# A change to a kernel

A Trainium2 kernel in Tile. Each change is traced through the code before it is run; then its result is given, and at the end why.

## The inputs

From the reference program:

~~~python
D_MODEL = 1024
BATCH = 1
SEQ = 512
DEPTH = 2
N_EVEN = (DEPTH + 1) // 2
N_ODD = DEPTH // 2
RMS_EPS = 1e-6
A_HEADS = 8
A_KV_HEADS = 2
A_HEAD_DIM = 64
A_WINDOW = 128
B_HEADS = 4
B_KEY_DIM = 64
B_VAL_DIM = 128
B_GATE_RANK = 16
B_GATE_TAU = 16.0
B_CHUNK = 64
C_HEADS = 8
C_HEAD_DIM = 128
C_BLOCK = 256
C_TOPK = 3
C_ROW_BLOCK = 128
REL_BUCKETS = 32
REL_MAX_DIST = 128
REL_HEADS = 8
MOE_GROUPS = 4
MOE_EXPERTS_PER_GROUP = 8
MOE_EXPERTS = MOE_GROUPS * MOE_EXPERTS_PER_GROUP
MOE_TOPK = 2
MOE_HIDDEN = 512
MOE_ROW_BLOCK = 128
EVEN_SPLITS = (A_HEADS * A_HEAD_DIM, A_KV_HEADS * A_HEAD_DIM, A_KV_HEADS * A_HEAD_DIM,
               B_HEADS * B_KEY_DIM, B_HEADS * B_KEY_DIM, B_HEADS * B_VAL_DIM,
               B_HEADS * B_VAL_DIM, B_GATE_RANK)
EVEN_IN = sum(EVEN_SPLITS)
EVEN_MIX = A_HEADS * A_HEAD_DIM + B_HEADS * B_VAL_DIM
ODD_MIX = C_HEADS * C_HEAD_DIM
kernel_name = 'hybrid_swa_gla_moba_hmoe_block'
_drawn_inputs = setup_inputs
def setup_inputs(seed: int = 0) -> dict:
    key = jax.random.key(seed)
    ks = iter(jax.random.split(key, 32))
    D = D_MODEL
    def nrm(shape, s):
        return jax.random.normal(next(ks), shape, jnp.float32) * s
    return {
        'x': nrm((BATCH, SEQ, D), 1.0),
        'c': nrm((BATCH, D), 1.0),
        'rel_bias': nrm((REL_BUCKETS, REL_HEADS), 0.5),
        'ada_w': nrm((DEPTH, D, 6 * D), 0.5 * D ** -0.5),
        'ada_b': nrm((DEPTH, 6 * D), 0.02),
        'norm1_w': 1.0 + nrm((DEPTH, D), 0.05),
        'norm2_w': 1.0 + nrm((DEPTH, D), 0.05),
        'even_w_in': nrm((N_EVEN, D, EVEN_IN), D ** -0.5),
        'even_w_out': nrm((N_EVEN, EVEN_MIX, D), EVEN_MIX ** -0.5),
        'a_q_norm': 1.0 + nrm((N_EVEN, A_HEAD_DIM), 0.05),
        'a_k_norm': 1.0 + nrm((N_EVEN, A_HEAD_DIM), 0.05),
        'a_sinks': nrm((N_EVEN, A_HEADS), 0.5),
        'b_gate_up': nrm((N_EVEN, B_GATE_RANK, B_HEADS * B_KEY_DIM), B_GATE_RANK ** -0.5),
        'b_gate_bias': nrm((N_EVEN, B_HEADS * B_KEY_DIM), 0.1),
        'b_out_norm': 1.0 + nrm((N_EVEN, B_VAL_DIM), 0.05),
        'odd_w_in': nrm((N_ODD, D, 3 * ODD_MIX), D ** -0.5),
        'odd_w_out': nrm((N_ODD, ODD_MIX, D), ODD_MIX ** -0.5),
        'c_q_norm': 1.0 + nrm((N_ODD, C_HEAD_DIM), 0.05),
        'c_k_norm': 1.0 + nrm((N_ODD, C_HEAD_DIM), 0.05),
        'moe_w_group': nrm((DEPTH, D, MOE_GROUPS), D ** -0.5),
        'moe_b_group': nrm((DEPTH, MOE_GROUPS), 0.01),
        'moe_w_expert': nrm((DEPTH, D, MOE_EXPERTS), D ** -0.5),
        'moe_b_expert': nrm((DEPTH, MOE_EXPERTS), 0.01),
        'moe_w1': nrm((DEPTH, MOE_EXPERTS, D, MOE_HIDDEN), D ** -0.5),
        'moe_w3': nrm((DEPTH, MOE_EXPERTS, D, MOE_HIDDEN), D ** -0.5),
        'moe_w2': nrm((DEPTH, MOE_EXPERTS, MOE_HIDDEN, D), MOE_HIDDEN ** -0.5),
    }
def setup_inputs(seed=0):
    import zlib
    import numpy as np
    out = dict(_drawn_inputs(seed))
    spreads = {}
    factors = {'a_q_norm': 8.0,
     'a_k_norm': 7.074,
     'a_sinks': 46.208,
     'b_gate_bias': 4.244,
     'b_out_norm': 4.119,
     'c_q_norm': 8.0,
     'c_k_norm': 8.0,
     'moe_b_group': 8.0,
     'moe_b_expert': 7.882}
    for name, (base, spread) in spreads.items():
        noise = np.random.default_rng([zlib.crc32(name.encode()), seed]).standard_normal(out[name].shape)
        drawn = base * np.exp(spread * noise) if base else spread * noise
        out[name] = jnp.asarray(drawn.astype(out[name].dtype))
    for name, factor in factors.items():
        out[name] = (out[name] * factor).astype(out[name].dtype)
    return out
~~~

## The kernel

This version passes the check below. Parts that the changes do not touch are left out, as marked.

~~~python
from contextlib import ExitStack
from collections import deque
import concourse.bass as bass
import concourse.tile as tile
from concourse import mybir
from concourse._compat import with_exitstack
F32 = mybir.dt.float32
F32R = mybir.dt.float32r
BF16 = mybir.dt.bfloat16
I32 = mybir.dt.int32
AF = mybir.ActivationFunctionType
OP = mybir.AluOpType
AX = mybir.AxisListType
DRAM = bass.MemoryType.DRAM
PSUM = bass.MemoryType.PSUM
P = 128
D = 1024
T = 512
KT = D // P
NT = T // P
E = 32
WIN = 64
HID = 512
NEG = -1.0e30
BIG = 4096.0
GSPLIT = 2
COMB = ((), (), (), (0,), (1,), (2,), (3,), (4,))
class Ring:
    def __init__(self, nc):
        self.nc = nc
        self.free = deque()
        self.pending = deque()
        self.loaded = {}
        self.where = {}
    def add(self, tiles, kind):
        for t in tiles:
            self.free.append((t, kind))
        self.pump()
    def drop(self, kind):
        self.free = deque(f for f in self.free if f[1] != kind)
        assert all(v[1] != kind for v in self.loaded.values())
    def push(self, key, fill, kinds="AB"):
        self.pending.append((key, fill, kinds))
    def pump(self):
        while self.pending:
            key, fill, kinds = self.pending[0]
            slot = next((f for f in self.free if f[1] in kinds), None)
            if slot is None:
                return
            self.free.remove(slot)
            self.pending.popleft()
            fill(slot[0])
            self.loaded[key] = slot
    def get(self, key):
        self.pump()
        return self.loaded[key][0]
    def done(self, key):
        self.free.append(self.loaded.pop(key))
        self.pump()
@with_exitstack
def tile_hybrid_block(ctx, tc, a, out, stop=None, dbg=None):
    nc = tc.nc
    V, S, G, PE, SP = nc.vector, nc.scalar, nc.gpsimd, nc.tensor, nc.sync
    def pool(stack, name, bufs=1, side="left", space=None):
        kw = dict(name=name, bufs=bufs)
        if space is not None:
            kw["space"] = space
        else:
            kw["side"] = side
            kw["reuse_waits"] = "tile"
        return stack.enter_context(tc.tile_pool(**kw))
# ... lines 72 to 75 left out
    cf = cst.tile([P, 544], F32, name="cf")
    ident, umat, slotrow, down32, jmat = cf[:, 0:128], cf[:, 128:256], cf[:, 256:384], cf[:, 384:416], cf[:, 416:544]
    x_t = cst.tile([P, NT, D], F32, name="x")
    ones = cst.tile([P, P], F32, name="ones")
    V.memset(ones, 1.0)
    onesb = cst.tile([P, P], BF16, name="onesb")
    V.memset(onesb, 1.0)
    trib = cst.tile([P, P], BF16, name="trib")
    sinkb = cst.tile([P, 8], F32, name="sinkb")
    farb = cst.tile([P, 8], F32, name="farb")
    wr = cst.tile([P, KT, 36], F32, name="wr")
    br = cst.tile([P, 36], F32, name="br")
    def load_small():
        G.dma_start(sinkb, a["a_sinks"][0:1, :].broadcast_to([P, 8]))
        G.dma_start(farb, a["rel_bias"][31:32, :].broadcast_to([P, 8]))
    def load_router(l):
        S.dma_start(wr[:, :, 0:4], a["moe_w_group"][l].rearrange("(k p) g -> p k g", p=P))
        S.dma_start(wr[:, :, 4:36], a["moe_w_expert"][l].rearrange("(k p) g -> p k g", p=P))
        S.dma_start(br[:, 0:4], a["moe_b_group"][l:l + 1, :].broadcast_to([P, 4]))
        S.dma_start(br[:, 4:36], a["moe_b_expert"][l:l + 1, :].broadcast_to([P, 32]))
    cols = cst.tile([P, 45], F32, name="cols")
    adabc = cst.tile([P, 96], F32, name="adabc")
    cond = cst.tile([P, KT], F32, name="cond")
    qk_e = cst.tile([P, 1], F32, name="qk_e")
    qk_o = cst.tile([P, 1], F32, name="qk_o")
    base = cst.tile([P, 1], F32, name="base")
    mcol = [[cst.tile([P, KT], F32, name=f"mc{l}_{j}") for j in range(4)] for l in range(2)]
    g2r = cst.tile([P, 512], F32, name="g2r")
    r2 = cst.tile([P, NT], F32, name="r2")
    lgt = cst.tile([P, NT, 36], F32, name="lgt")
    vbias = dram.tile([8, 768], F32, name="vbias")
    ring, aring = Ring(nc), Ring(nc)
    NA, NC, NB = 3, 2, 9
    slots_c = []
    def q_ada_cols(j, c):
        def fill(t):
            SP.dma_start(
                t.rearrange("p (k c) -> p k c", k=8),
                a["ada_w"][0, :, 1024 * j + 256 * c:1024 * j + 256 * c + 256].rearrange("(k p) c -> p k c", p=P))
        ring.push(("adac", j, c), fill, "CTA")
    ada = deque()
    def q_ada(l, j):
        for k in range(KT):
            def fill(t, k=k):
                SP.dma_start(t, a["ada_w"][l, 128 * k:128 * k + 128, 1024 * j:1024 * j + 1024])
            aring.push((l, j, k), fill, "C")
            ada.append((l, j, k))
    def q_cols(key, w, c0, n):
        kk = 2048 // n
        for i in range(KT // kk):
            def fill(t, i=i):
                SP.dma_start(
                    t.rearrange("p (k c) -> p k c", k=kk),
                    w[128 * kk * i:128 * kk * (i + 1), c0:c0 + n].rearrange("(k p) c -> p k c", p=P))
            yield (key, i), fill
    def q_wout(l):
        for i in range(4):
            def fill(t, i=i):
                tv = t.rearrange("p (k c) -> p k c", k=2)
                if l == 0 and i < 2:
                    w = a["even_w_out"][0]
                    for kv in range(2):
                        r = kv * 256 + 128 * i
                        SP.dma_start(tv[kv * 64:kv * 64 + 64, :, :],
                                     w[r:r + 128, :].rearrange("(k p) c -> p k c", p=64))
                else:
                    w = a["even_w_out"][0] if l == 0 else a["odd_w_out"][0]
                    SP.dma_start(tv, w[256 * i:256 * i + 256, :].rearrange("(k p) c -> p k c", p=P))
# ... lines 144 to 146 left out
            def fill(t, i=i):
                tv = t.rearrange("p (k m c) -> p k m c", k=2, m=2)
                for m, w in enumerate((a["moe_w1"], a["moe_w3"])):
                    SP.dma_start(tv[:, :, m, :],
                                 w[l, e, 256 * i:256 * i + 256, :].rearrange("(k p) c -> p k c", p=P))
            ring.push(("w13", l, e, i), fill, "ABC")
        for i in range(2):
            def fill(t, i=i):
                SP.dma_start(t.rearrange("p (k c) -> p k c", k=2),
                             a["moe_w2"][l, e, 256 * i:256 * i + 256, :].rearrange("(k p) c -> p k c", p=P))
            ring.push(("w2", l, e, i), fill, "ABC")
    def q_list(items):
        for it in items:
            ring.push(it[0], it[1], "A")
# ... lines 161 to 180 left out
    def rsqrt(sm, ss, n, inv, tag, out=None):
        v = sm.tile([P, n], F32, name=f"rv_{tag}")
        y = sm.tile([P, n], F32, name=f"ry_{tag}")
        t = sm.tile([P, n], F32, name=f"rt_{tag}")
        V.tensor_scalar(v, ss, inv, 1e-6, op0=OP.mult, op1=OP.add)
        S.activation(t, v, AF.Ln)
        S.activation(y, t, AF.Exp, scale=-0.5)
        V.scalar_tensor_tensor(t, y, -0.5, y, op0=OP.mult, op1=OP.mult)
        V.tensor_tensor(t, t, v, OP.mult)
        r = y if out is None else out
        V.scalar_tensor_tensor(r, t, 1.5, y, op0=OP.add, op1=OP.mult)
        return r
    acc_of, g1_of = {}, []
    def scale_col(l, j, m, k0, n):
        n0 = 8 + (0 if j == 1 else 16) + 8 * l + k0
        V.scalar_tensor_tensor(m, m, 1.0, cols[:, n0:n0 + n], op0=OP.add, op1=OP.mult)
    def ada_cols(tmp, ps, condb, quart, j, c):
        key = ("adac", j, c)
        w = ring.get(key).rearrange("p (k c) -> p k c", k=8)
        acc = tmp.tile([P, 256], F32, name="adac", bufs=2)
        if j == 1:
            p = ps.tile([P, 512], F32, name="pa")
# ... lines 203 to 212 left out
        p = ps.tile([P, 512], F32, name="pa")
# ... lines 214 to 219 left out
    def ada_step(tmp, ps, n=1):
        for _ in range(n):
# ... lines 222 to 226 left out
            if k == 0:
                rows = [tmp.tile([1, 512], F32, name="adarow", bufs=2) for _ in range(2 * (j in (2, 5)))]
                for h, row in enumerate(rows):
                    S.dma_start(row, a["ada_b"][lm:lm + 1, 1024 * j + 512 * h:1024 * j + 512 * h + 512])
                acc_of[lm, j] = tmp.tile([P, D], F32, name="adaacc"), rows
# ... lines 232 to 239 left out
            if j in (2, 5):
                p = None
                for h in range(2):
                    hs = slice(512 * h, 512 * h + 512)
                    if j == 2 or h == 0:
                        p = ps.tile([P, 512], F32, name="pa")
# ... lines 246 to 252 left out
            else:
                p = ps.tile([P, 512], F32, name="pa")
# ... lines 255 to 261 left out
    def transpose_to(ps, blocks, name="pa"):
        t = ps.tile([P, 512], F32, name=name)
        for i, b in enumerate(blocks):
            PE.transpose(t[:, 128 * i:128 * i + 128], b, ident)
        return t
    for l in range(2):
        s1, s2 = "left", "right"
        with ExitStack() as att:
            hp = pool(att, f"hT{l}", side=s2)
            hTh = hp.tile([P, KT, T], F32R, name=f"hTh{l}")
            hTl = hp.tile([P, KT, T], F32R, name=f"hTl{l}")
# ... lines 273 to 276 left out
            g1_of.append(com.tile([P, D], F32, name="g1"))
            def split_w(src, flat=True):
                hi = com.tile([P, 512], F32R, name="whi", bufs=2)
                lo = com.tile([P, 512], F32R, name="wlo", bufs=2)
                S.copy(hi, src)
                G.tensor_tensor(lo, src, hi.bitcast(F32), OP.subtract)
                return hi, lo
            def proj_tok(key, n_ada):
                banks = [ppP.tile([P, 512], F32, name="pp") for _ in range(NT)]
# ... lines 286 to 296 left out
            def proj_T(get, m, n_ada):
                bank = ppP.tile([P, 512], F32, name="pp")
                for q in range(2):
                    hi = com.tile([P, 4, 128], F32R, name="whi", bufs=2)
                    lo = com.tile([P, 4, 128], F32R, name="wlo", bufs=2)
# ... lines 302 to 311 left out
            def head_norm(src, nh, hd, dst):
                sq = com.tile([P, 512], F32, name="sq", bufs=2)
                S.activation(sq[:, 0:nh * hd], src, AF.Square)
                st = sm.tile([P, nh], F32, name=f"st{nh}")
                V.tensor_reduce(st, sq[:, 0:nh * hd].rearrange("p (h d) -> p h d", h=nh), axis=AX.X, op=OP.add)
                r = rsqrt(sm, st, nh, 1.0 / hd, f"h{nh}")
                V.tensor_tensor(dst, src.rearrange("p (h d) -> p h d", h=nh),
                                r.unsqueeze(2).broadcast_to([P, nh, hd]), OP.mult)
            def fetch_raw(bank):
                raw = com.tile([P, 512], F32, name="raw", bufs=2)
                S.copy(raw, bank)
                return raw
            if l == 0:
                per = pool(att, "per0", side=s1)
                oAh = per.tile([P, 4, T], F32R, name="oAh")
                oAl = per.tile([P, 4, T], F32R, name="oAl")
                vb = per.tile([P, NT, 512], F32, name="vb")
                kbT = per.tile([P, 2, T], F32, name="kbT")
                qbT = per.tile([P, 2, T], F32, name="qbT")
                kd = per.tile([P, NT, 256], F32, name="kd")
                dec = per.tile([P, 2, 8], F32, name="dec")
                wab = per.tile([P, KT, 16], F32, name="wab")
            else:
                qkp = pool(att, "qk1", side=s2)
                per = pool(att, "per1", side=s1)
                qg1 = qkp.tile([P, 4, T], F32, name="qg1")
                kg1 = qkp.tile([P, 4, T], F32, name="kg1")
                oA = [per.tile([P, 4, T], F32R, name=f"o{n}") for n in ("Ah", "Al")]
                strip1 = per.tile([P, 4, 256], F32, name="strip1")
            with ExitStack() as ln:
                tmp = pool(ln, f"lnt{l}", side=s1)
                if l == 0:
                    rowsb = tmp.tile([45, P], F32, name="rowsb")
                    SP.dma_start(rowsb, a["ROWS"])
                    SP.dma_start(cf, a["CF"][:, 0:544])
                    condb = tmp.tile([P, KT, 32], F32, name="condb")
                    quart = tmp.tile([P, 1], F32, name="quart")
                    S.dma_start(quart, a["CF"][:, 672:673])
                    adabr = tmp.tile([96, P], F32, name="adabr")
# ... lines 351 to 353 left out
                    slots_c += [wA.tile([P, 2048], F32, name=f"wC{i}") for i in range(NC)]
                    slots_a = [wA.tile([P, 2048], F32, name=f"wA{i}") for i in range(NA)]
                    ring.add(slots_c, "C")
                    ring.add([tmp.tile([P, 2048], F32, name=f"wT{i}") for i in range(2)], "T")
                    ring.add(slots_a, "A")
                    cf2 = tmp.tile([P, 128], F32, name="cf2")
                    G.dma_start(cf2, a["CF"][:, 544:672])
                    relb = tmp.tile([33, 8], F32, name="relb")
# ... lines 362 to 365 left out
                    p = ppA.tile([P, 512], F32, name="pa")
                    PE.transpose(p[:, 0:45], rowsb, ident[0:45, 0:45])
                    V.tensor_copy(cols, p[:, 0:45])
                    e8 = sm.tile([P, KT], F32, name="e8")
# ... lines 370 to 374 left out
                    p = ppA.tile([P, 512], F32, name="pa")
# ... lines 376 to 379 left out
                ss = sm.tile([P, NT], F32, name="ss")
                xn = tmp.tile([P, NT, D], F32, name="xn")
# ... lines 382 to 393 left out
                for k in range(KT):
# ... lines 395 to 398 left out
                    t = tmp.tile([P, T], F32, name="ht", bufs=2)
# ... lines 400 to 405 left out
                if l == 0:
                    for h in range(2):
                        hs = slice(384 * h, 384 * h + 384)
                        cb = com.tile([33, 512], F32, name="raw", bufs=2)
                        G.dma_start(cb[:, 0:384], a["CB"][:, hs])
                        p = ppA.tile([P, 512], F32, name="pa")
                        PE.matmul(p[0:8, 0:384], relb, cb[:, 0:384], start=True, stop=True)
                        vrow = com.tile([8, 512], F32, name="sq", bufs=2)
# ... lines 414 to 428 left out
            def add_out(banks, i, c2, eng):
                cs = slice(512 * c2, 512 * c2 + 512)
                yt = com.tile([P, 512], F32, name="sq", bufs=2)
                V.tensor_tensor(yt, banks, g1_of[l][:, cs], OP.mult)
                eng.tensor_tensor(x_t[:, i, cs], x_t[:, i, cs], yt, OP.add)
            def out_a(c2, oh, ol):
                banks = [ppP.tile([P, 512], F32, name="pp") for _ in range(NT)]
# ... lines 436 to 448 left out
            def split_wout():
                for k in range(4):
                    w = ring.get(("wo", l, 2 + k // 2)).rearrange("p (k c) -> p k c", k=2)[:, k % 2, :]
                    hi, lo = whf[:, 1024 * k:1024 * k + 1024], wlf[:, 1024 * k:1024 * k + 1024]
                    S.copy(hi, w)
                    G.tensor_tensor(lo, w, hi.bitcast(F32), OP.subtract)
                    if k % 2 == 1:
                        ring.done(("wo", l, 2 + k // 2))
            def out_b(i, oh, ol):
                ts = slice(128 * i, 128 * i + 128)
                banks = [ppP.tile([P, 512], F32, name="pp") for _ in range(2)]
                for c2 in range(2):
                    for k in range(4):
                        cs = slice(1024 * k + 512 * c2, 1024 * k + 512 * c2 + 512)
                        for o_, wf, st_, sp_ in ((oh, whf, k == 0, False), (oh, wlf, False, False),
                                                 (ol, whf, False, k == 3)):
                            PE.matmul(banks[c2], o_[:, k, ts], wf[:, cs], start=st_, stop=sp_)
                    add_out(banks[c2], i, c2, V)
            sc2, sh2 = mcol[l][2], mcol[l][3]
            def fold_router():
                t = com.tile([P, KT, 36], F32, name="sq", bufs=2)
                V.tensor_tensor(t, wr, sh2.unsqueeze(2).broadcast_to([P, KT, 36]), OP.mult)
                p = ppA.tile([P, 512], F32, name="pa")
                for k in range(KT):
                    PE.matmul(p[:, 0:36], ones, t[:, k, :], start=(k == 0), stop=(k == KT - 1))
                V.tensor_tensor(br, p[:, 0:36], br, OP.add)
                V.tensor_tensor(wr, wr, sc2.unsqueeze(2).broadcast_to([P, KT, 36]), OP.mult)
            def norm2(tmp, i):
                junk = tmp.tile([P, D], F32, name="xn2")
                ss = sm.tile([P, 1], F32, name="ss2")
# ... lines 479 to 481 left out
                for q in range(2):
                    t = com.tile([P, 4, 128], F32, name=("raw", ("stg", "pt")[l])[q], bufs=2 + l * q)
# ... lines 484 to 486 left out
                p = ppA.tile([P, 512], F32, name="pa")
# ... lines 488 to 490 left out
            def flip_strip(dst, kind, h0, hk):
                vba = vbias[:]
                S.dma_start(hk, bass.AP(tensor=vba.tensor, offset=vba.offset + 384 * kind + 768 * h0,
                                        ap=[[1, 128], [768, 2], [1, 256]]))
                p = ppA.tile([P, 512], F32, name="pa")
                PE.matmul(p, jmat, hk, start=True, stop=True)
                S.copy(dst, p.rearrange("p (h c) -> p h c", h=2))
            if l == 0:
                sq_ = ExitStack()
                per2 = pool(sq_, "swq", side=s1)
                qT = per2.tile([P, 4, T], F32, name="qT")
                kT = per2.tile([P, T], F32, name="kT")
                va = per2.tile([P, NT, 128], F32, name="va")
# ... lines 504 to 517 left out
                with ExitStack() as g1s:
                    gp = pool(g1s, "gla", side=s1)
                    guprow = gp.tile([17, 256], F32, name="guprow")
                    S.dma_start(guprow[0:16, :], a["b_gate_up"][0])
                    S.dma_start(guprow[16:17, :], a["b_gate_bias"][0:1, :])
                    abT = gp.tile([17, T], F32, name="abT")
                    V.memset(abT, 1.0)
                    la = gp.tile([P, NT, 256], F32, name="la")
                    eb = [gp.tile([P, T], F32, name=f"eb{q}") for q in range(2)]
                    kdT = gp.tile([P, 8, 64], F32, name="kdT")
                    b = proj_T(lambda q: wab[:, 4 * q:4 * q + 4, :], 16, 1)
                    V.tensor_copy(abT[0:16, :], b[0:16, :])
                    for i in range(NT):
                        p = ppA.tile([P, 512], F32, name="pa")
                        PE.matmul(p[:, 0:256], abT[:, 128 * i:128 * i + 128], guprow, start=True, stop=True)
                        az = com.tile([P, 512], F32, name="sq", bufs=2)[:, 0:256]
# ... lines 534 to 537 left out
                    for pr in range(2):
                        p = ppA.tile([P, 512], F32, name="pa")
# ... lines 540 to 552 left out
                for i in range(NT):
                    raw = fetch_raw(banks[i])
                    stg = com.tile([P, 4, 2, 64], F32, name="stg", bufs=2)
# ... lines 556 to 559 left out
                with ExitStack() as sw:
                    swp = pool(sw, "swa", side=s1)
                    strip = swp.tile([P, 8, 256], F32, name="strip")
                    for h0 in range(0, 8, 2):
                        hk = swp.tile([P, 2, 2, 256], F32, name="lg", bufs=3)
                        flip_strip(strip[:, h0:h0 + 2, :], 0, h0, hk[:, 0])
                    sink2 = sinkb.rearrange("p (v a b) -> p a v b", v=2, a=2)
                    def swa_a(g2, n):
                        k0 = 0 if n == 0 else 128
                        nk = 128 + k0
                        pk = [ppA.tile([P, 512], F32, name="pa") for _ in range(2)]
                        lg = swp.tile([P, 2, 2, 256], F32, name="lg", bufs=3)
                        m4 = sm.tile([P, 4], F32, name="m4")
                        den = sm.tile([P, 4], F32, name="den")
                        es = sm.tile([P, 4], F32, name="es")
# ... lines 575 to 603 left out
                    def swa_b(g2, n, lg):
                        nb = 1 if n == 0 else 2
                        pt = swp.tile([P, 2, 2, 256], F32, name="pt", bufs=2)
# ... lines 607 to 611 left out
                        po = ppA.tile([P, 512], F32, name="pa")
# ... lines 613 to 634 left out
                srb = gp.tile([P, 4, T], F32, name="srb")
                st = gp.tile([P, 8, 2, 128], F32, name="state")
# ... lines 637 to 640 left out
                for c in range(7):
                    i, r0 = c // 2, 64 * (c % 2)
                    p = ppA.tile([P, 512], F32, name="pa")
# ... lines 644 to 652 left out
                for hh in range(4):
                    def get(q, hh=hh):
                        return ring.get(("rb", q)).rearrange("p (k c) -> p k c", k=4)[:, :, 128 * hh:128 * hh + 128]
                    b = proj_T(get, 128, 1)
                    s1t = com.tile([P, 512], F32, name="sq", bufs=2)
# ... lines 658 to 664 left out
                oBh = op_.tile([P, 4, T], F32R, name="oBh")
                oBl = op_.tile([P, 4, T], F32R, name="oBl")
                at_of, stg_of = {}, {}
                def gla_a(i):
                    ts = slice(128 * i, 128 * i + 128)
                    at = at_of[i] = gp.tile([P, 4, 128], F32, name="at", bufs=2)
                    pa2 = [ppA.tile([P, 512], F32, name="pa") for _ in range(2)]
                    for hh in range(4):
                        pr, od = hh // 2, hh % 2
                        PE.matmul(pa2[od][:, 128 * pr:128 * pr + 128], kbT[64 * od:64 * od + 64, pr, ts],
                                  qbT[64 * od:64 * od + 64, pr, ts], start=True, stop=True)
                    for od in range(2):
                        V.tensor_tensor(at[:, od::2, :], pa2[od][:, 0:256].rearrange("p (h q) -> p h q", h=2),
                                        umat.unsqueeze(1).broadcast_to([P, 2, 128]), OP.mult)
                def gla_b(i):
                    at = at_of.pop(i)
                    stg = stg_of[i] = com.tile([P, 4, 128], F32, name="stg", bufs=2)
                    for od in range(2):
                        po = ppA.tile([P, 512], F32, name="pa")
# ... lines 684 to 696 left out
                def gla_c(i):
                    ts = slice(128 * i, 128 * i + 128)
                    stg = stg_of.pop(i)
                    p = transpose_to(ppA, [stg[:, hh] for hh in range(4)])
                    ob = com.tile([P, 4, 128], F32, name="sq", bufs=2)
                    V.tensor_tensor(ob, p.rearrange("p (h t) -> p h t", h=4), srb[:, :, ts], OP.mult)
                    S.copy(oBh[:, :, ts], ob)
                    V.tensor_tensor(oBl[:, :, ts], ob, oBh[:, :, ts].bitcast(F32), OP.subtract)
# ... lines 705 to 735 left out
            else:
                g0 = ExitStack()
                g0p = pool(g0, "g0", side=s1)
                vts = [g0p.tile([P, NT, 512], F32, name="vt0")]
                qg = [g0p.tile([P, 4, T], F32, name="qg0"), qg1]
                kg = [g0p.tile([P, 4, T], F32, name="kg0"), kg1]
                strips = [g0p.tile([P, 4, 256], F32, name="strip0"), strip1]
                oT = [oA]
                def prep_strip(g):
                    for h0 in range(0, 4, 2):
                        hk = com.tile([P, 512], F32, name="lg", bufs=3)
                        flip_strip(strips[g][:, h0:h0 + 2, :], 1, 4 * g + h0,
                                   hk.rearrange("p (h c) -> p h c", h=2))
                def qk_proj(j, g):
                    banks = proj_tok(("o", j, g), 0 if j == g == 0 else 1)
                    for i in range(NT):
                        raw = fetch_raw(banks[i])
                        rv = raw.rearrange("p (h d) -> p h d", h=4)
                        head_norm(raw, 4, 128, rv)
                        p = transpose_to(ppA, [rv[:, hh] for hh in range(4)]).rearrange("p (h t) -> p h t", h=4)
                        ts = slice(128 * i, 128 * i + 128)
                        if j == 0:
                            V.tensor_scalar(qg[g][:, :, ts], p, qk_o, None, op0=OP.mult)
                        else:
                            S.copy(kg[g][:, :, ts], p)
                def v_proj(g):
                    banks = proj_tok(("o", 2, g), 1)
                    for i in range(NT):
                        S.copy(vts[g][:, i, :], banks[i])
                def unit_a(g, i, hh):
                    nk = 128 * (i + 1)
                    p = ppA.tile([P, 512], F32, name="pa")
                    PE.matmul(p[:, 0:nk], qg[g][:, hh, 128 * i:128 * i + 128], kg[g][:, hh, 0:nk], start=True, stop=True)
                    lg = com.tile([P, 512], F32, name="lg", bufs=3)
                    m1 = sm.tile([P, 1], F32, name="m1")
                    nf, h = max(nk - 256, 0), 4 * g + hh
                    if nf:
                        m0 = sm.tile([P, 1], F32, name="m0")
# ... lines 774 to 778 left out
                    dn = sm.tile([P, 1], F32, name="dn")
# ... lines 780 to 783 left out
                def unit_b(g, i, hh, lg):
                    nk = 128 * (i + 1)
                    pt = com.tile([P, 512], F32, name="pt", bufs=3)
                    p = transpose_to(ppA, [lg[:, 128 * j:128 * j + 128] for j in range(i + 1)])
                    S.copy(pt[:, 0:nk], p[:, 0:nk])
                    po = ppA.tile([P, 512], F32, name="pa")
# ... lines 790 to 796 left out
                def units(g, i):
                    last = None
                    for hh in range(4):
                        lg = unit_a(g, i, hh)
                        if last is not None:
                            unit_b(*last)
                        last = (g, i, hh, lg)
                    unit_b(*last)
# ... lines 805 to 819 left out
                vts.append(g1p.tile([P, NT, 512], F32, name="vt1"))
                oB = [g1p.tile([P, 4, T], F32R, name=f"o{n}") for n in ("Bh", "Bl")]
# ... lines 822 to 846 left out
        h2h = h2p.tile([P, NT, D], F32R, name=f"h2h{l}")
        h2l = h2p.tile([P, NT, D], F32R, name=f"h2l{l}")
        wB = pool(moe, f"wB{l}", side=s1)
        ring.add([wB.tile([P, 2048], F32, name=f"wB{l}_{i}") for i in range(NB)], "B")
        tiles = ((0, 1, 2, 3), (3, 2, 1, 0))[l]
        mk_ = pool(moe, f"mk{l}", side=s1)
        rd = mk_.tile([P, NT, E], F32, name="rd")
        gd = mk_.tile([P, NT, E], F32, name="gd")
        cnt = mk_.tile([1, E], I32, name="cnt")
        with ExitStack() as rt:
            rp = pool(rt, f"rt{l}", side=s1)
            ps = pool(rt, f"rtp{l}", bufs=2, space=PSUM)
            def rtile(shape, name, dt=F32):
                return rp.tile([P] + shape, dt, name=name)
            def bc(ap, n):
                return ap.unsqueeze(2).broadcast_to([P, NT, n])
            for i in tiles:
                S.activation(h2h[:, i, :], x_t[:, i, :], AF.Identity, scale=r2[:, i:i + 1])
                if i != tiles[3]:
                    t = rp.tile([P, D], F32, name="hx", bufs=2)
                    S.activation(t, x_t[:, i, :], AF.Identity, scale=r2[:, i:i + 1])
                    G.tensor_tensor(h2l[:, i, :], t, h2h[:, i, :].bitcast(F32), OP.subtract)
            def first_max(src, n, tag):
                m = rtile([NT], f"m_{tag}")
                V.tensor_reduce(m, src, axis=AX.X, op=OP.max)
                w = rtile([NT, n], f"w_{tag}")
                V.tensor_tensor(w, src, bc(m, n), OP.is_equal)
                V.tensor_tensor(w, w, down32[:, 0:n].unsqueeze(1).broadcast_to([P, NT, n]), OP.mult)
                f = rtile([NT], f"f_{tag}")
                V.tensor_reduce(f, w, axis=AX.X, op=OP.max)
                V.tensor_tensor(w, w, bc(f, n), OP.is_equal)
                return m, w
            gl_ = lgt[:, :, 0:4]
            gm, goh = first_max(gl_, 4, "g")
            V.tensor_scalar(goh, goh, -NEG, NEG, op0=OP.mult, op1=OP.add)
            ml = rtile([NT, E], "ml")
            V.tensor_tensor(ml.rearrange("p t (g e) -> p t g e", g=4),
                            lgt[:, :, 4:36].rearrange("p t (g e) -> p t g e", g=4),
                            goh.unsqueeze(3).broadcast_to([P, NT, 4, 8]), OP.add)
            v1, mk1 = first_max(ml, E, "1")
            V.scalar_tensor_tensor(ml, mk1, 2 * NEG, ml, op0=OP.mult, op1=OP.add)
# ... lines 888 to 890 left out
            pr_ = ps.tile([P, NT, E], F32, name="prk")
            for i in range(NT):
                for i2_ in range(i + 1):
                    PE.matmul(pr_[:, i, :], trib if i2_ == i else onesb, mkb[:, i2_, :], start=(i2_ == 0), stop=(i2_ == i))
            pc = ps.tile([P, E], F32, name="pcn")
            for i in range(NT):
                PE.matmul(pc, onesb, mkb[:, i, :], start=(i == 0), stop=(i == NT - 1))
            md = rtile([NT, E], "md")
            V.tensor_scalar(md, mkb, BIG, -BIG, op0=OP.mult, op1=OP.add)
            V.tensor_tensor(rd, pr_, md, OP.add)
            V.tensor_copy(cnt, pc[0:1, :])
            ge = rtile([NT, 4], "ge")
            tc.keep_in_program_order(V.tensor_tensor(ge, gl_, bc(gm, 4), OP.subtract))
            S.activation(ge, ge, AF.Exp)
            pg = rtile([NT], "pg")
            V.tensor_reduce(pg, ge, axis=AX.X, op=OP.add)
            V.reciprocal(pg, pg)
            ex = rtile([NT], "ex")
            tc.keep_in_program_order(V.tensor_tensor(ex, v2, v1, OP.subtract))
            S.activation(ex, ex, AF.Exp)
            g_1 = rtile([NT], "g_1")
# ... lines 912 to 919 left out
        if stop == f"route_{l}":
            dbg(rd.rearrange("p i e -> p (i e)"), 0, 128)
            dbg(gd.rearrange("p i e -> p (i e)"), 1, 128)
            return
        ps = pool(moe, f"mps{l}", bufs=1, space=PSUM)
        mt = pool(moe, f"mt{l}", side=s2)
        mu = pool(moe, f"mu{l}", side=s2)
        def select(rdx, m, tag):
            sel = (mu if tag else mt).tile([P, NT, m], F32R, name=f"sel{tag}")
            ne = m // WIN
            V.tensor_tensor(sel.rearrange("p i (e s) -> p i e s", e=ne),
                            slotrow[:, 0:m].rearrange("p (e s) -> p e s", e=ne).unsqueeze(1).broadcast_to([P, NT, ne, WIN]),
                            rdx.unsqueeze(3).broadcast_to([P, NT, ne, WIN]), OP.is_equal)
            return sel
        def gather(sel, m, h, psn):
            cs = slice(512 * h, 512 * h + 512)
            p = ps.tile([P, 512], F32, name=psn, bufs=1)
            for i in range(NT):
                PE.matmul(p[0:m], sel[:, i, :], h2h[:, i, cs], start=(i == 0), stop=False)
                PE.matmul(p[0:m], sel[:, i, :], h2l[:, i, cs], start=False, stop=(i == NT - 1))
                yield p
        def modulate(dst, src, kk, eng):
            if eng is S:
                S.activation(dst, src, AF.Identity, scale=sc2[:, kk:kk + 1], bias=sh2[:, kk:kk + 1])
            else:
                V.tensor_scalar(dst, src, sc2[:, kk:kk + 1], sh2[:, kk:kk + 1], op0=OP.mult, op1=OP.add)
        def flip_rows(xg, xT, q):
            p = ps.tile([P, 512], F32, name="tr", bufs=2)
            for k in range(4):
                PE.transpose(p[:, 128 * k:128 * k + 128], xg[:, 512 * q + 128 * k:512 * q + 128 * k + 128], ident)
            for k in range(4):
                modulate(xT[:, 4 * q + k, :], p[:, 128 * k:128 * k + 128], 4 * q + k, (V, S)[k % 2])
        def flip_sel(sel, m, psn, nb, tag):
            p = ps.tile([P, 512], F32, name=psn, bufs=nb)
            for i in range(NT):
                PE.transpose(p[0:m, 128 * i:128 * i + 128], sel[:, i, :].bitcast(F32), ident)
            s2s = []
            for ee in range(m // WIN):
                t = (mu if tag else mt).tile([P, T], F32R, name=f"s2{tag}", bufs=1 if tag else 4)
                S.copy(t[0:64], p[64 * ee:64 * ee + 64])
                V.tensor_copy(t[64:128], p[64 * ee:64 * ee + 64])
                s2s.append(t)
            return s2s
        def stage1_k(e, p, xT, off, k):
            w = ring.get(("w13", l, e, k // 2)).rearrange("p (k m c) -> p k m c", k=2, m=2)
            for h in range(2):
                PE.matmul(p[64 * h:64 * h + 64, :], xT[:, k, off:off + 64], w[:, k % 2, :, 256 * h:256 * h + 256],
                          start=(k == 0), stop=(k == KT - 1), skip_group_check=True)
        def act(p, tag):
            gt = mu.tile([P, 256], F32, name=tag)
            S.activation(gt, p[:, 0:256], AF.Silu)
            V.tensor_tensor(gt, gt, p[:, 256:512], OP.mult)
            return gt
        def flip_hidden(gt, psn, nb):
            p = ps.tile([P, 512], F32, name=psn, bufs=nb)
            for c2 in range(2):
                PE.transpose(p[:, 128 * c2:128 * c2 + 128], gt[:, 128 * c2:128 * c2 + 128], ident)
            gT = mu.tile([P, 2, 128], F32, name="gT")
            S.copy(gT, p[:, 0:256].rearrange("p (c s) -> p c s", c=2))
            return gT
        def stage2(e, gT, psn, between={}, low=(G, V)):
            py = ps.tile([P, 512], F32, name=psn, bufs=1)
            for kt in range(4):
                for do in between.get(kt, ()):
                    do()
                w = ring.get(("w2", l, e, kt // 2)).rearrange("p (k c) -> p k c", k=2)
                for h in range(2):
                    PE.matmul(py[64 * h:64 * h + 64, :], gT[:, kt % 2, 64 * (kt // 2):64 * (kt // 2) + 64],
                              w[:, kt % 2, 512 * h:512 * h + 512], start=(kt == 0), stop=(kt == 3),
                              skip_group_check=True)
            yt = mu.tile([P, 512], F32, name="ytm")
            V.tensor_tensor(yt, py, g2r, OP.mult)
            y2 = mu.tile([P, 2, 512], F32R, name="y2", bufs=2)
            for h in range(2):
                hs, ls = slice(64 * h, 64 * h + 64), slice(64 - 64 * h, 128 - 64 * h)
                S.copy(y2[hs, h, :], yt[hs])
                low[h].tensor_tensor(y2[ls, h, :], yt[hs], y2[hs, h, :].bitcast(F32), OP.subtract)
            return y2
        def combine(e, s2, y2, j, psn, nb, tmp=None):
            i, h = j // 2, j % 2
            p = ps.tile([P, 512], F32, name=psn, bufs=nb)
            PE.matmul(p, s2[:, 128 * i:128 * i + 128], y2[:, h, :], start=True, stop=True)
            xs = x_t[:, i, 512 * h:512 * h + 512]
            if tmp is None:
                V.scalar_tensor_tensor(xs, p, gd[:, i, e:e + 1], xs, op0=OP.mult, op1=OP.add)
            else:
                t = mu.tile([P, 512], F32, name=tmp)
                S.activation(t, p, AF.Identity, scale=gd[:, i, e:e + 1])
                G.tensor_tensor(xs, xs, t, OP.add)
        ready, part = {}, {}
        def prep_a(pr):
            sel = select(rd[:, :, 2 * pr:2 * pr + 2], 128, "")
            xg = mt.tile([P, D], F32, name="xg")
            part[pr] = (sel, xg)
        def prep_x(pr):
            ready[pr] = [mt.tile([P, KT, 128], F32, name="xT"), None]
        def prep_s(pr):
            ready[pr][1] = flip_sel(part[pr][0], 128, "tr", 2, "")
        def overflow(e, cv):
            V.memset(base, float(WIN))
            with tc.For_i(1, (cv + (WIN - 1)) // WIN):
                rdw = mu.tile([P, NT], F32, name="rdw")
                V.tensor_scalar(rdw, rd[:, :, e], base, None, op0=OP.subtract)
                sel = select(rdw.unsqueeze(2), WIN, "o")
                xgo = mu.tile([P, 512], F32, name="ytm")
                for h, (psn, eng) in enumerate((("ov", V.tensor_copy), ("py", S.copy))):
                    for p in gather(sel, WIN, h, psn):
                        pass
                    eng(xgo[64 * h:64 * h + 64], p[0:64])
                xTo = mu.tile([P, 512], F32, name="xTo").rearrange("p (k s) -> p k s", k=KT)
                p = ps.tile([P, 512], F32, name="cmb", bufs=2)
                for k in range(4):
                    PE.transpose(p[:, 128 * k:128 * k + 128], xgo[:, 128 * k:128 * k + 128], ident)
                for h in range(2):
                    for k in range(4):
                        modulate(xTo[:, 4 * h + k, :], p[:, 128 * k + 64 * h:128 * k + 64 * h + 64], 4 * h + k, (V, S)[k % 2])
                po = ps.tile([P, 512], F32, name="ov", bufs=1)
                for k in range(KT):
                    stage1_k(e, po, xTo, 0, k)
                gto = act(po, "gto")
                s2o = flip_sel(sel, WIN, "cmb", 2, "o")[0]
                y2o = stage2(e, flip_hidden(gto, "py", 1), "ov", low=(V, V))
                for j in (0, 2, 4, 6, 1, 3, 5, 7):
                    combine(e, s2o, y2o, j, "cmb", 2, {4: "xTo", 3: "ytm"}.get(j))
                V.tensor_scalar(base, base, float(WIN), None, op0=OP.add)
        with tc.manual_schedule():
            prep_a(0)
            prep_x(0)
            sel, xg = part[0]
            for h in range(2):
                hs = slice(512 * h, 512 * h + 512)
                i = tiles[3]
                V.scalar_tensor_tensor(h2l[:, i, hs], x_t[:, i, hs], r2[:, i:i + 1], h2h[:, i, hs].bitcast(F32),
                                       op0=OP.mult, op1=OP.subtract)
                for p in gather(sel, 128, h, ("gat", "ov")[h]):
                    pass
                S.copy(xg[:, hs], p)
            for h in range(2):
                flip_rows(xg, ready[0][0], h)
            pend = None
            for e in range(E):
# ... lines 1061 to 1065 left out
                p = ps.tile([P, 512], F32, name="h13", bufs=1)
                for k in range(KT):
                    stage1_k(e, p, xT, 64 * odd, k)
                    if pend is not None:
                        for j in COMB[k]:
                            combine(*pend, j, "cmb", 2)
                gt = act(p, "gt")
                if e == 0:
                    prep_s(0)
                    s2s = ready[0][1]
                cv = nc.values_load(cnt[0:1, e:e + 1], min_val=0, max_val=T)
                with tc.If(cv > WIN):
                    overflow(e, cv)
                for i in range(4):
                    ring.done(("w13", l, e, i))
                between = {1: [], 2: [], 3: []}
                if pend is not None:
                    between = {kt: [lambda j=j, pd=pend: combine(*pd, j, "cmb", 2) for j in (4 + kt,)] for kt in (1, 2, 3)}
                if more:
                    sel, xg = part[pr + 1]
                    it = gather(sel, 128, odd, "gat")
                    for _ in range(GSPLIT):
                        next(it)
                    gT = flip_hidden(gt, "tr", 2)
                    for pg in it:
                        pass
                    if odd:
                        S.copy(xg[:, 512:1024], pg)
                        prep_x(pr + 1)
                        for q in range(2):
                            between[q + 1].append(lambda q=q: flip_rows(xg, ready[pr + 1][0], q))
                    else:
                        V.tensor_copy(xg[:, 0:512], pg)
                else:
                    gT = flip_hidden(gt, "tr", 2)
                y2 = stage2(e, gT, "py", between, (G, V) if more or not odd else (V, V))
                if more and odd:
                    prep_s(pr + 1)
                    part.pop(pr + 1)
                for i in range(2):
                    ring.done(("w2", l, e, i))
                pend = (e, s2s[odd], y2)
            if l == 0:
                S.preload_act_table_set("natural_log_exp_and_others")
            for j in range(8):
                combine(*pend, j, "cmb", 2)
        ring.drop("B")
        ring.drop("C")
# ... lines 1114 to 1117 left out
def _consts():
# ... lines 1119 to 1131 left out
    for h in range(2):
        for m in range(384):
# ... lines 1134 to 1137 left out
            if d < 16:
                b = d
            else:
                b = min(16 + int(np.log(f(d) / f(16)) / f(math.log(8.0)) * f(16)), 31)
            cb[b, 384 * h + m] = 1.0
    return {"CF": cfm, "CB": cb}
def _rows(inputs):
    import numpy as np
    v = {n: np.asarray(inputs[n]) for n in ("c", "norm1_w", "norm2_w", "a_q_norm", "a_k_norm", "b_out_norm",
                                            "c_q_norm", "c_k_norm")}
    return np.concatenate([v["c"].reshape(8, 128), v["norm1_w"].reshape(16, 128), v["norm2_w"].reshape(16, 128),
                           np.tile(v["a_q_norm"], 2), np.tile(v["a_k_norm"], 2), v["b_out_norm"], v["c_q_norm"],
                           v["c_k_norm"]])
_INS = ['x', 'c', 'rel_bias', 'ada_w', 'ada_b', 'norm1_w', 'norm2_w', 'even_w_in', 'even_w_out', 'a_q_norm',
        'a_k_norm', 'a_sinks', 'b_gate_up', 'b_gate_bias', 'b_out_norm', 'odd_w_in', 'odd_w_out', 'c_q_norm',
        'c_k_norm', 'moe_w_group', 'moe_b_group', 'moe_w_expert', 'moe_b_expert', 'moe_w1', 'moe_w3', 'moe_w2']
def kernel(**inputs):
# ... lines 1155 to 1162 left out
    for name, v in host.items():
        arrays[f"in_{name}"] = v
        aps[name] = nc.dram_tensor(f"in_{name}", v.shape, mybir.dt.from_np(v.dtype), kind="ExternalInput").ap()
    o = nc.dram_tensor("out_0", (1, T, D), F32, kind="ExternalOutput").ap()
# ... lines 1167 to 1171 left out
~~~

## The check

Each version is built for the chip and then run in the instruction-level simulator with its race detector on. The run must end, and the outputs must be finite and agree with the reference within bounds. A version can fail by a data race, a semaphore race, a deadlock, NaN or inf, wrong values, a read of memory that it has not written, or a refusal by the build. The simulator fills memory that was never written with NaN and refuses most reads of bytes that still belong to an earlier tile. Tile gives a tile its slot at its first write; tiles of one tag take their slots in the order in which the code first writes them, while other ready work may be reordered; a deadlock over slots is found when the kernel is built.

## Change 1, to the kernel above

~~~diff
--- before.py
+++ after.py
@@ -977,7 +977,9 @@
             gT = mu.tile([P, 2, 128], F32, name="gT")
             S.copy(gT, p[:, 0:256].rearrange("p (c s) -> p c s", c=2))
             return gT
-        def stage2(e, gT, psn, between={}, low=(G, V)):
+        def new_y2():
+            return mu.tile([P, 2, 512], F32R, name="y2", bufs=2)
+        def stage2(e, gT, psn, between={}, low=(G, V), y2=None):
             py = ps.tile([P, 512], F32, name=psn, bufs=1)
             for kt in range(4):
                 for do in between.get(kt, ()):
@@ -989,7 +991,7 @@
                               skip_group_check=True)
             yt = mu.tile([P, 512], F32, name="ytm")
             V.tensor_tensor(yt, py, g2r, OP.mult)
-            y2 = mu.tile([P, 2, 512], F32R, name="y2", bufs=2)
+            y2 = new_y2() if y2 is None else y2
             for h in range(2):
                 hs, ls = slice(64 * h, 64 * h + 64), slice(64 - 64 * h, 128 - 64 * h)
                 S.copy(y2[hs, h, :], yt[hs])
@@ -1015,33 +1017,38 @@
             ready[pr] = [mt.tile([P, KT, 128], F32, name="xT"), None]
         def prep_s(pr):
             ready[pr][1] = flip_sel(part[pr][0], 128, "tr", 2, "")
+        def window(e, first, y2o):
+            rdw = mu.tile([P, NT], F32, name="rdw")
+            V.tensor_scalar(rdw, rd[:, :, e], first, None, op0=OP.subtract)
+            sel = select(rdw.unsqueeze(2), WIN, "o")
+            xgo = mu.tile([P, 512], F32, name="ytm")
+            for h, (psn, eng) in enumerate((("ov", V.tensor_copy), ("py", S.copy))):
+                for p in gather(sel, WIN, h, psn):
+                    pass
+                eng(xgo[64 * h:64 * h + 64], p[0:64])
+            xTo = mu.tile([P, 512], F32, name="xTo").rearrange("p (k s) -> p k s", k=KT)
+            p = ps.tile([P, 512], F32, name="cmb", bufs=2)
+            for k in range(4):
+                PE.transpose(p[:, 128 * k:128 * k + 128], xgo[:, 128 * k:128 * k + 128], ident)
+            for h in range(2):
+                for k in range(4):
+                    modulate(xTo[:, 4 * h + k, :], p[:, 128 * k + 64 * h:128 * k + 64 * h + 64], 4 * h + k, (V, S)[k % 2])
+            po = ps.tile([P, 512], F32, name="ov", bufs=1)
+            for k in range(KT):
+                stage1_k(e, po, xTo, 0, k)
+            gto = act(po, "gto")
+            s2o = flip_sel(sel, WIN, "cmb", 2, "o")[0]
+            stage2(e, flip_hidden(gto, "py", 1), "py", low=(V, V), y2=y2o)
+            for n, j in enumerate((0, 2, 4, 6, 1, 3, 5, 7)):
+                combine(e, s2o, y2o, j, *(("cmb", 2), ("cmb", 2), ("ov", 1))[n % 3], tmp={4: "xTo", 3: "ytm"}.get(j))
         def overflow(e, cv):
-            V.memset(base, float(WIN))
-            with tc.For_i(1, (cv + (WIN - 1)) // WIN):
-                rdw = mu.tile([P, NT], F32, name="rdw")
-                V.tensor_scalar(rdw, rd[:, :, e], base, None, op0=OP.subtract)
-                sel = select(rdw.unsqueeze(2), WIN, "o")
-                xgo = mu.tile([P, 512], F32, name="ytm")
-                for h, (psn, eng) in enumerate((("ov", V.tensor_copy), ("py", S.copy))):
-                    for p in gather(sel, WIN, h, psn):
-                        pass
-                    eng(xgo[64 * h:64 * h + 64], p[0:64])
-                xTo = mu.tile([P, 512], F32, name="xTo").rearrange("p (k s) -> p k s", k=KT)
-                p = ps.tile([P, 512], F32, name="cmb", bufs=2)
-                for k in range(4):
-                    PE.transpose(p[:, 128 * k:128 * k + 128], xgo[:, 128 * k:128 * k + 128], ident)
-                for h in range(2):
-                    for k in range(4):
-                        modulate(xTo[:, 4 * h + k, :], p[:, 128 * k + 64 * h:128 * k + 64 * h + 64], 4 * h + k, (V, S)[k % 2])
-                po = ps.tile([P, 512], F32, name="ov", bufs=1)
-                for k in range(KT):
-                    stage1_k(e, po, xTo, 0, k)
-                gto = act(po, "gto")
-                s2o = flip_sel(sel, WIN, "cmb", 2, "o")[0]
-                y2o = stage2(e, flip_hidden(gto, "py", 1), "ov", low=(V, V))
-                for j in (0, 2, 4, 6, 1, 3, 5, 7):
-                    combine(e, s2o, y2o, j, "cmb", 2, {4: "xTo", 3: "ytm"}.get(j))
-                V.tensor_scalar(base, base, float(WIN), None, op0=OP.add)
+            y2o = new_y2()
+            window(e, float(WIN), y2o)
+            with tc.If(cv > 2 * WIN):
+                V.memset(base, 2.0 * WIN)
+                with tc.For_i(2, (cv + (WIN - 1)) // WIN):
+                    window(e, base, y2o)
+                    V.tensor_scalar(base, base, float(WIN), None, op0=OP.add)
         with tc.manual_schedule():
             prep_a(0)
             prep_x(0)
~~~

### Trace

1. The diff in order.
   - `new_y2()` wraps the `y2` allocation (`mu`, tag `y2`, bufs=2, [P,2,512] F32R), and `stage2` gains `y2=None`.
   - `y2 = new_y2() if y2 is None else y2` replaces the allocation inside `stage2`.
   - `window(e, first, y2o)` holds the old loop body. Its `stage2` goes to bank tag `py` instead of `ov`, its combines rotate `cmb`,`cmb`,`ov`, and its result tile is supplied by the caller.
   - `overflow` runs one window at 64 outside any loop. Under `tc.If(cv > 2 * WIN)` it then sets `base` to 128 and loops from 2.

2. Main path. `stage2(e, gT, "py", between, ...)` passes no `y2`, so `new_y2()` runs at the same point as before, after `yt` is written. The tile keeps tag, shape and bufs. Nothing changes for experts with cv <= 64.

3. Do the windows cover every routed row once? The old loop ran 1..ceil(cv/64)-1, with `base` = 64, 128, and so on.
   - cv=65: ceil is 2. The old loop made one trip at 64; now there is one direct window at 64 and the inner If is false.
   - cv=128: ceil is 2, one window, and 128 > 128 is false.
   - cv=129: ceil is 3. The direct window at 64 is followed by For_i(2,3), one trip at base 128.
   - cv=300: ceil is 5. The direct window at 64 is followed by trips 2, 3, 4 at 128, 192, 256, as before.
   - cv=512: ceil is 8, and trips 2..7 run at 128..448.
   The sets are equal. No trip count is zero when the inner If is taken.

4. Operand `first`. `V.tensor_scalar(rdw, rd[:, :, e], first, None, op0=OP.subtract)` takes the float 64.0 in the direct window and the [P,1] tile `base` in the loop. The Trainium skill's VectorE page allows a scalar operand to be an fp32 immediate or a [P,1] operand. Both give rd minus the start, and these small integers are exact in fp32. `base` is written by `V.memset(base, 2.0 * WIN)` in the inner If before the loop reads it, and advanced at the end of each trip. The direct window does not read it, so the missing memset there leaves nothing stale.

5. Does the `y2` tag run out of slots? At overflow for e >= 1, `pend` holds y2(e-1), whose combines j=5,6,7 come later in `between`. y2(e-2) had its last combine before this point: its j=5..7 were in expert e-1's stage2. So one slot is free and y2o takes it at its first `S.copy(y2[hs, h, :], yt[hs])`. Loop trips reuse that same tile, so no third slot is asked for. y2(e) is first written after `between` has run the pend combines and after the overflow block, when both slots can be had. At e=0 there is no pend. A wait cycle does not form.

6. Is y2o fully written before the combines read it? For h=0, hs=0:64 and ls=64:128; for h=1 they swap. Both 512-column planes get all 128 partitions in every window. The combine matmul reads `y2[:, h, :]` over 128 partitions against s2o, whose halves 0:64 and 64:128 are both copied. No unwritten bytes are read.

7. Can window 2 overwrite y2o while window 1 combines still read it? Both accesses are to the same tile object, so Tile records write-after-read from the PE matmuls to the S and V writes entering the loop. From trip 2 to trip 3 the plain `For_i` back edge is a drain and an all-engine barrier. The hazard is ordered in both cases.

8. Bank tag `py`. Within a window: gather h=1 fills `py` and `S.copy` drains 64 rows; `flip_hidden(gto, "py", 1)` transposes into a new `py`, and `S.copy(gT, ...)` drains it; then stage2 allocates the third `py`. Its first matmul uses gT as stationary operand, so it follows that copy anyway. `V.tensor_tensor(yt, py, g2r, ...)` drains it. No one holds two `py` tiles at once. The main `py` of expert e-1 was drained into its `ytm` earlier, and expert e's main `py` comes after the overflow. Bufs=1 suffices.

9. Accumulation bits in `py`. The h=0 group writes partitions 0:64 and h=1 writes 64:128, each with start at kt=0. The Trainium skill's PSUM page makes the cleared region bank times written quadrants, so groups in quadrants 0-1 and 2-3 do not clear each other. The transposes left in the bank earlier are overwritten by start=True.

10. The combine rotation. The star applies to the indexed tuple: n=0..7 gives cmb,cmb,ov,cmb,cmb,ov,cmb,cmb. Every `ov` has bufs=1 and `cmb` bufs=2, matching their other uses. At n=2, `ov` last held `po`, drained by `act` on S (Silu) and V (mult); gto must exist before stage2, hence before this combine. At n=5, j=3, the bank waits for the n=2 `S.activation` reader to finish. In the next window `ov` for gather waits for that n=5 read. Total banks: gat 1, ov 1, tr 2, cmb 2, h13 1, py 1 = 8, unchanged.

11. Scratch reuse. n=2 is j=4 with tmp `xTo`; the xTo matrix was last read by `stage1_k`, before act. n=5 is j=3 with tmp `ytm`; yt was last read by the V subtraction that finished y2o. `G.tensor_tensor(xs, xs, t, OP.add)` takes SBUF only, since S moves the PSUM data first. The next window rewrites `ytm` with xgo, ordered by the slot's release. `rdw`, `selo`, `gto`, `gT` and `s2o` each have their readers inside the window, so the second copy does not need the first alive. The main `gt` has its own tag and survives.

12. Nested control. `window` calls `ring.get` for w13 and w2 of expert e; `ring.done` for either comes after overflow. The main stage1 gets ran the pump first, and no slot is freed within the If, so no weight DMA becomes conditional through the extra copy. y2o is first written in the outer If and last used perhaps in the inner loop; its release must follow all accessors, which is how Tile defines it. The tiles that cross the inner If are all tracked.

13. Weighing. No count, slot, bank or operand fails. The riskiest new access is the loop's rewrite of y2o, a tile born outside the loop and read by PE matmuls. It closes through the dependency on the single `y2o` object and the barrier of `tc.For_i(2, ...)`. The remaining doubt is the builder's handling of one more If level around a loop. The forecast is that the version builds, runs to the end and agrees with the reference.

Verdict before the run: it passes the check (chance of passing: 86 in 100).

### Result

The version passed the check.

## Why change 1 passed

A near version deadlocked:

~~~text
DeadlockException: Deadlock detected!
Tile y2_3341 (needed by I-3257, BassTileConditionalBlock from kernel.py::1081) is waiting for a slot of tag 'y2' (without tag= or offset=, a tile's tag is its name) of pool 'mu0' (bufs=2); only 1 of that tag's slots is held (by y2_3199), but this control-flow block can't start until as many are free as its body uses.
If the tiles on a line above must be live at the same time, raise bufs= for their tag or give some of them another tag.
  line 1171, in kernel: with tile.TileContext(nc) as tc:
~~~

From that version to this one:

~~~diff
--- before.py
+++ after.py
@@ -978,5 +978,7 @@
             S.copy(gT, p[:, 0:256].rearrange("p (c s) -> p c s", c=2))
             return gT
-        def stage2(e, gT, psn, between={}, low=(G, V)):
+        def new_y2():
+            return mu.tile([P, 2, 512], F32R, name="y2", bufs=2)
+        def stage2(e, gT, psn, between={}, low=(G, V), y2=None):
             py = ps.tile([P, 512], F32, name=psn, bufs=1)
             for kt in range(4):
@@ -990,5 +992,5 @@
             yt = mu.tile([P, 512], F32, name="ytm")
             V.tensor_tensor(yt, py, g2r, OP.mult)
-            y2 = mu.tile([P, 2, 512], F32R, name="y2", bufs=2)
+            y2 = new_y2() if y2 is None else y2
             for h in range(2):
                 hs, ls = slice(64 * h, 64 * h + 64), slice(64 - 64 * h, 128 - 64 * h)
@@ -1016,5 +1018,5 @@
         def prep_s(pr):
             ready[pr][1] = flip_sel(part[pr][0], 128, "tr", 2, "")
-        def window(e, first):
+        def window(e, first, y2o):
             rdw = mu.tile([P, NT], F32, name="rdw")
             V.tensor_scalar(rdw, rd[:, :, e], first, None, op0=OP.subtract)
@@ -1037,13 +1039,14 @@
             gto = act(po, "gto")
             s2o = flip_sel(sel, WIN, "cmb", 2, "o")[0]
-            y2o = stage2(e, flip_hidden(gto, "py", 1), "py", low=(V, V))
+            stage2(e, flip_hidden(gto, "py", 1), "py", low=(V, V), y2=y2o)
             for n, j in enumerate((0, 2, 4, 6, 1, 3, 5, 7)):
                 combine(e, s2o, y2o, j, *(("cmb", 2), ("cmb", 2), ("ov", 1))[n % 3], tmp={4: "xTo", 3: "ytm"}.get(j))
         def overflow(e, cv):
-            window(e, float(WIN))
+            y2o = new_y2()
+            window(e, float(WIN), y2o)
             with tc.If(cv > 2 * WIN):
                 V.memset(base, 2.0 * WIN)
                 with tc.For_i(2, (cv + (WIN - 1)) // WIN):
-                    window(e, base)
+                    window(e, base, y2o)
                     V.tensor_scalar(base, base, float(WIN), None, op0=OP.add)
         with tc.manual_schedule():
~~~

Where it could most easily have broken is the count of `y2` slots at the overflow block. The tag has `bufs=2`. When expert e reaches `with tc.If(cv > WIN)`, `pend` still holds the y2 of expert e-1, because its combines for j = 5, 6, 7 sit in `between`. One slot is left.

In the near version each `window` call let `stage2` allocate its own `y2`. One call stands directly in `overflow` and one in the loop, so the block's body used two tiles of the tag. The message gives the rule that decides the case: the block "can't start until as many are free as its body uses". It also names only one held slot, by `y2_3199`, likely the tile in `pend`. Two were needed and one was free. That tile's release waits on combines issued after the block, so the block could not start. That the two tiles of the body are used one after the other did not help.

Here `y2o = new_y2()` runs once, and both calls receive it. `y2 = new_y2() if y2 is None else y2` then allocates nothing inside a window, so the body needs one slot and one is free. Sharing is sound because both windows access one tracked tile, so the later writes wait for the earlier combines.

On a chip. No chip run of this version is shown, and a pass in the simulator leaves that open.

The trace in hindsight. The forecast was right. Step 5 decided it: one slot held by `pend`, one free, and one `y2o` serving the direct window and every trip. It argued from liveness inside the body, without the block-entry rule that the message states; the count comes out the same. Step 13 ranked the rewrite of `y2o` in the loop as the riskiest access, while the near version's run shows that the slot count was the sharper edge. The pass settles step 13's doubt about one more If level around a loop for this build. Steps 3, 10 and 11 recount correctly: windows 64 to 448 for cv = 512, eight banks, and n = 2 and 5 on `ov`.

To carry over. When a loop body is copied out in front of its loop inside a Tile conditional, count the slots of each tag that the whole block's body now takes, and compare that with the slots free at block entry, where a tile whose last reader is issued after the block still holds its slot. The count of slots cannot exceed `bufs`: `ytm` has one slot and is allocated several times in each window, and the block still builds.
